# A change to a kernel

A Trainium2 kernel in Tile. Each change is traced through the code before it is run; then its result is given, and at the end why.

## The inputs

From the reference program:

~~~python
D_MODEL = 1024
BATCH = 1
SEQ = 512
DEPTH = 1
CHUNK = 64
EPS = 1e-6
HG_HEADS = 8
HG_DK = 128
HG_DV = D_MODEL // HG_HEADS
HG_WIDTH_K = HG_HEADS * HG_DK
HG_WIDTH_V = HG_HEADS * HG_DV
GDN_QK_HEADS = 8
GDN_V_HEADS = 16
GDN_DK = 128
GDN_DV = 128
GDN_WIDTH_K = GDN_QK_HEADS * GDN_DK
GDN_WIDTH_V = GDN_V_HEADS * GDN_DV
CONV_K = 4
D_FF = 2816
IN_SIZES = (HG_WIDTH_K, HG_WIDTH_K, HG_WIDTH_V, HG_WIDTH_V,
            GDN_WIDTH_K, GDN_WIDTH_K, GDN_WIDTH_V, GDN_V_HEADS, GDN_V_HEADS, GDN_WIDTH_V,
            D_MODEL, D_MODEL)
IN_WIDTH = sum(IN_SIZES)
kernel_name = "hgrn2_gdn_gated_macaron_block"
_drawn_inputs = setup_inputs
def setup_inputs(seed: int = 0) -> dict:
    key = jax.random.key(seed)
    ks = jax.random.split(key, 20)
    f32 = jnp.float32
    L = DEPTH
    def dense(k, shape):
        return jax.random.normal(k, shape, f32) * shape[-2] ** -0.5
    def gain(k, shape):
        return 1.0 + 0.05 * jax.random.normal(k, shape, f32)
    A = jax.random.uniform(ks[8], (L, GDN_V_HEADS), f32, 1.0, 16.0)
    dt = jnp.exp(jax.random.uniform(ks[9], (L, GDN_V_HEADS), f32, math.log(1e-3), math.log(1e-1)))
    dt_bias = dt + jnp.log(-jnp.expm1(-dt))
    return {
        "x": jax.random.normal(ks[0], (BATCH, SEQ, D_MODEL), f32),
        "ffn1_norm": gain(ks[1], (L, D_MODEL)),
        "ffn1_w_in": dense(ks[2], (L, D_MODEL, 2 * D_FF)),
        "ffn1_w_out": dense(ks[3], (L, D_FF, D_MODEL)),
        "mix_norm": gain(ks[4], (L, D_MODEL)),
        "w_in": dense(ks[5], (L, D_MODEL, IN_WIDTH)),
        "hgrn_lb_logits": 0.5 * jax.random.normal(ks[6], (L + 1, HG_WIDTH_K), f32),
        "hgrn_out_norm": gain(ks[7], (L, HG_DV)),
        "gdn_conv_w": 0.5 * jax.random.normal(ks[10], (L, CONV_K, 2 * GDN_WIDTH_K + GDN_WIDTH_V), f32),
        "gdn_a_log": jnp.log(A),
        "gdn_dt_bias": dt_bias,
        "gdn_out_norm": gain(ks[11], (L, GDN_DV)),
        "w_branch_hgrn": dense(ks[12], (L, HG_WIDTH_V, D_MODEL)),
        "w_branch_gdn": dense(ks[13], (L, GDN_WIDTH_V, D_MODEL)),
        "w_out": dense(ks[14], (L, D_MODEL, D_MODEL)),
        "ffn2_norm": gain(ks[15], (L, D_MODEL)),
        "ffn2_w_in": dense(ks[16], (L, D_MODEL, 2 * D_FF)),
        "ffn2_w_out": dense(ks[17], (L, D_FF, D_MODEL)),
        "final_norm": gain(ks[18], (D_MODEL,)),
    }
def setup_inputs(seed=0):
    import zlib
    import numpy as np
    out = dict(_drawn_inputs(seed))
    spreads = {}
    factors = {'hgrn_lb_logits': 3.155, 'hgrn_out_norm': 3.602, 'gdn_out_norm': 3.592, 'ffn2_norm': 3.122}
    for name, (base, spread) in spreads.items():
        noise = np.random.default_rng([zlib.crc32(name.encode()), seed]).standard_normal(out[name].shape)
        drawn = base * np.exp(spread * noise) if base else spread * noise
        out[name] = __import__('jax').numpy.asarray(drawn.astype(out[name].dtype))
    for name, factor in factors.items():
        out[name] = (out[name] * factor).astype(out[name].dtype)
    return out
~~~

## The kernel

This version passes the check below. Parts that the changes do not touch are left out, as marked.

~~~python
from contextlib import ExitStack, nullcontext
import numpy as np
import concourse.bass as bass
import concourse.tile as tile
from concourse import mybir
F32 = mybir.dt.float32
F32R = mybir.dt.float32r
I32 = mybir.dt.int32
AF = mybir.ActivationFunctionType
ALU = mybir.AluOpType
PSUM = bass.MemoryType.PSUM
DRAM = bass.MemoryType.DRAM
P = 128
T = 512
NT = T // P
D = 1024
KD = D // P
FF = 2816
KF = FF // P
EPS = 1e-6
HH = 8
QH = 8
VH = 16
C_F1, C_MX, C_F2, C_FN, C_HN, C_GN, C_LB, C_CV = 0, 8, 16, 24, 32, 33, 34, 50
# ... lines 25 to 33 stand in the diff
RW, SW, COMB, LEAD = 6, 4, 8, 9
FOLD1 = (0, 0, 0, 0, 1), (0, 0, 1)
FOLD2 = 0
ORDER = [*range(4, 19), 20, 21, 0, 1, 2, 3, 19]
# ... lines 38 to 45 stand in the diff
EASE = 2.5
LANES = {"a": 2, "b": 2, "d": 1, "e": 1}
WAIT = 4
# ... lines 49 to 52 left out
        self.left, self.at, self.idle, self.now = dict(places), {}, {}, 0.0
        self.busy, self.asked, self.cur, self.dense = [], [], None, False
    def start(self, rank, gen):
        th = type("Thread", (), {})()
        th.rank, th.gen, th.t = rank, gen, self.cur.t if self.cur else self.now
        self.resume(th)
    def fire(self, event):
        self.at[event] = self.cur.t
    def put(self, tag, n=1):
        self.left[tag] += n
    def resume(self, th):
        was, self.cur = self.cur, th
        th.want = next(th.gen, None)
# ... lines 66 to 112 left out
def body(tc, xT, cst, sqc, hmask, dta, w1o, w1a, w2a, wt, wn, wab, wbh, wbg, wo, w1b, w2b, yT, dbg=None):
    nc = tc.nc
    pe, act, dve, pool, sp = nc.tensor, nc.scalar, nc.vector, nc.gpsimd, nc.sync
    ctx = ExitStack()
    cp = ctx.enter_context(tc.tile_pool(name="cp", bufs=1))
    wp = ctx.enter_context(tc.tile_pool(name="wp", bufs=1))
    psd = ctx.enter_context(tc.tile_pool(name="psd", bufs=2, space=PSUM))
    psc = ctx.enter_context(tc.tile_pool(name="psc", bufs=1, space=PSUM))
    dr = ctx.enter_context(tc.tile_pool(name="dr", bufs=1, space=DRAM))
    cp.tile([P, 96], F32, name="edge")
    h = cp.tile([P, KD, T], F32, name="h")
    uh = cp.tile([P, KD, T], F32R, name="uh")
    ul = cp.tile([P, KD, T], F32R, name="ul")
    acc = cp.tile([P, T], F32, name="acc")
    rbc = cp.tile([P, T], F32, name="rbc")
    cs = cp.tile([P, 256], F32, name="cs")
    sq = cp.tile([P, 3, P], F32, name="sq")
    ident, tri, strict = sq[:, 0], sq[:, 1], sq[:, 2]
    hm = cp.tile([P, 5, 64], F32, name="hm")
    dtab = cp.tile([P, 32], F32, name="dtab")[:16, :2]
    ones = cp.tile([P, P], F32, name="ones")
    dve.memset(ones, 1.0)
    mhalf = cp.tile([P, 16], F32, name="mhalf")
    dve.memset(mhalf, -0.5)
    rcols = cp.tile([P, 16], F32, name="rcol")
    rcol, rhalf = rcols[:, 0:4], rcols[:, 8:12]
    taken = [0]
    def pair(lane=None):
# ... lines 141 to 146 left out
        raw = wp.tile([P, 512], F32, tag="raw", name="raw", bufs=RB)
# ... lines 148 to 153 left out
        pe.matmul(pt, ah, bh, start=first, stop=False)
        pe.matmul(pt, ah, bl, start=False, stop=False)
        pe.matmul(pt, al, bh, start=False, stop=last)
    def dense(src, nk, xs, m=P, n=T, lane=None):
        if lane is None:
            pt = psd.tile([P, T], F32, tag="mm", name="pmm")
# ... lines 160 to 187 left out
    def stats(pl, last):
        def sums():
            pt = psc.tile([P, T], F32, tag="pd", name="pst")
            for i in range(NT):
                c = slice(i * P, (i + 1) * P)
                pe.matmul(pt[:, i:i + 1], acc[:, c], ones[:, :1], start=True, stop=False)
                pe.matmul(pt[:, i:i + 1], last[:, c], ones[:, :1], start=False, stop=True)
            root(pl, pt[:, :4], rcol)
        def spread():
            pb = psc.tile([P, T], F32, tag="pd", name="pbc")
            for i in range(NT):
                pe.matmul(pb[:, i * P:(i + 1) * P], rcol[:, i:i + 1].to_broadcast([P, P]), ident,
                          start=True, stop=True)
            act.copy(rbc, pb)
        return sums, spread
# ... lines 203 to 208 left out
        def __init__(self, src, readers=1, fast=False):
            self.src, self.left, self.fast = src, readers, fast
    class Unit:
        def __init__(self, raws, operand, run, comb=None, drop=(), fold=None, lane=None):
            self.raws, self.operand, self.run, self.comb, self.drop, self.fold = raws, operand, run, comb, drop, fold
            self.lane = lane
    def plain(src, nk, xs, where, n=T, fold=False, roomy=lambda k: False):
        held = {}
        def unit(k):
            w_ = min(4, nk - k)
            raw = Raw(src[:, k * P:(k + w_) * P], fast=roomy(k))
            def run(hi, lo):
                if k == 0:
                    held["pt"] = where()
                for i in range(w_):
                    c = slice(i * P, (i + 1) * P)
                    mm3(held["pt"][:, :n], hi[:, c], lo[:, c], *xs(k + i), k + i == 0, k + i == nk - 1)
            return Unit([raw], lambda: raw.tile[:, :w_ * P], run, drop=(raw,), fold=raw.src if fold and k >= fold - 1 else None)
        return [unit(k) for k in range(0, nk, 4)], held
    def stream(units, fp, early, hooks, posts):
        waiting = [r for u in units for r in u.raws]
# ... lines 230 to 234 left out
        room = [99]
        def loads():
            while waiting and room[0]:
# ... lines 238 to 243 left out
                    wp.tile([P, T], F32, tag="raw", name="raw", bufs=RB)
                sp.dma_start(r.tile[:, :r.src.shape[-1]], r.src)
                n.append(waiting.pop(0))
                room[0] -= 1
        def ahead(t, most):
# ... lines 249 to 256 left out
            while combs[0] < min(t + COMB, len(units)) and not any(r in waiting for r in units[combs[0]].raws):
# ... lines 258 to 261 left out
            for l in (1, 0):
                for _ in range(most):
                    m = done[l]
                    i = lanes[l][m] if m < len(lanes[l]) else len(units)
                    if i >= min(t + LEAD, len(units)) or i >= combs[0] and units[i].fold is None or \
                            any(r in waiting for r in units[i].raws) or m >= WB // 2 and lanes[l][m - WB // 2] > t:
# ... lines 268 to 285 left out
        for t, u in enumerate(units):
            for f in hooks.get(t, ()):
                f()
            assert parts[t] and t not in fresh, t
            u.run(*parts[t][1:])
            for f in posts.get(t, ()):
# ... lines 292 to 299 stand in the diff
            def f():
                a, b = (z.tile if isinstance(z, Raw) else v[z] for z in (x, y))
                v[n] = fp.tile([P, T], F32, name="sw", bufs=SW)
                dve.tensor_tensor(v[n], a, b, op=op)
                for z in (x, y):
                    if isinstance(z, Raw):
                        z.left -= 1
            return f
        def prod(o, c, new=None):
            def run(hi, lo):
                if new:
                    v["pt"] = psc.tile([P, T], F32, tag="p" + new, name="px", bufs=LANES[new]) if new != "m" else \
                        psd.tile([P, T], F32, tag="mm", name="px")
                for i in range(4):
                    k = slice(i * P, (i + 1) * P)
                    mm3(v["pt"][:, one[c]], hi[:, k], lo[:, k], xo[o][0][:, i], xo[o][1][:, i], i == 0, i == 3)
            return run
        def sums(n, add, twice=False):
            t, pt = fp.tile([P, T], F32, name=n, bufs=2 if n == "fa" else 1), v["pt"]
            t2, p2, add = (x.rearrange("p (a t) -> p a t", t=256) for x in (t, pt, add))
            dve.tensor_tensor(t2, p2, add.to_broadcast([P, 2, 256]) if twice else add, op=ALU.add)
            return t
        def f0():
            v["p1"] = fp.tile([P, 256], F32, name="p1", bufs=2)
# ... lines 324 to 342 stand in the diff
        of = lambda n: lambda: v[n]
        s1, s2 = comb("s1", a21, a22, ALU.add), comb("s2", "s1", a11, ALU.subtract)
        return [
            Unit([a11, a21], raw(a11), prod(0, 0, "m"), drop=(a11,), fold=a11.src, lane=1),
            Unit([a22, a12], of("s2"), prod(2, 0, "a"), lane=0, comb=lambda: (s1(), s2())),
            Unit([], raw(a12), prod(3, 1), drop=(a12,), fold=a12.src, lane=1),
# ... lines 349 to 363 stand in the diff
        scaled = lambda k: lambda: dve.scalar_tensor_tensor(xn[:, k], h[:, k], cs[:, c0 + k:c0 + k + 1], rbc,
                                                            op0=ALU.mult, op1=ALU.mult)
        work = ((scaled(0), scaled(1)), (scaled(2), scaled(3), less(dve, t1, b12, b11)),
# ... lines 367 to 372 stand in the diff
    def ffn(w1, w2, c0, after, slow, lead=None, last=None):
        with tc.tile_pool(name="ff", bufs=1) as fp, \
                tc.manual_schedule(engines={x.engine for x in (pe, act, dve, pool, sp)}):
            room = lambda n, m, dt=F32: fp.tile([P, m, T], dt, tag="room" + n, name="room" + n)
            rooms = dict(a=room("a", 8), b=room("b", 9))
            xs = fp.tile([P, 28, T], F32R, name="xs")
            units, posts, hooks = [], {}, {}
            on = lambda t, f: posts.setdefault(t, []).append(f)
            mm = lambda: psd.tile([P, T], F32, tag="mm", name="pmm")
            lane = lambda x: lambda: psc.tile([P, T], F32, tag="p" + x, name="pmm", bufs=LANES[x])
            def gate(p, a, b, mul=dve):
                g = rooms["b"][:, p] if p < 9 else rooms["a"][:, p - 9] if p < 17 else \
                    fp.tile([P, T], F32, name="g", bufs=1)
                for x, y, c in zip(a, b, (slice(0, T),) if len(a) == 1 else (slice(0, 256), slice(256, 512))):
                    mul.tensor_tensor(g[:, c], x, y, op=ALU.mult)
                if p >= 17:
                    hi, lo = uh[:, 24 - p], ul[:, 24 - p]
                    act.copy(hi, g)
                    dve.tensor_tensor(lo, g, hi.bitcast(F32), op=ALU.subtract)
            def columns(pts, n, p, eng=dve, mul=dve):
                v = [None, None]
                def scale(i):
                    def f():
                        pt = pts[i]()
                        v[i] = fp.tile([P, T], F32, name=n[i], bufs=2 - i)
                        eng.tensor_tensor(v[i], pt, rbc, op=ALU.mult)
# ... lines 399 to 402 left out
            if lead is not None:
                pts, rest = opening(fp)
# ... lines 405 to 411 left out
            else:
                sums, spread = stats(fp, rbc)
                hooks[1], hooks[2] = [sums], [spread]
                start = 3
            for p in range(done, slow):
                us = []
                for n in range(2):
                    x, held = plain(w1[ORDER[p], n], KD, ux, lane("a" if lead is None else "b") if p == done and (lead is None or n == 0) else mm, fold=FOLD1[lead is None][p], roomy=lambda k: n if lead is not None or p else 0)
                    units += x
                    us.append((len(units) - 1, held))
                f = columns([lambda x=x: x["pt"] for _, x in us], ("fa", "uc"), p)
                on(max(us[0][0], start), f[0])
                on(us[1][0], f[1])
                on(us[1][0], f[2])
# ... lines 426 to 432 stand in the diff
            def part(p):
                def f():
                    if p == 9:
                        rb = room("b", 9, F32R)
                        freed.extend(rb[:, k] for k in range(9))
                    hi, lo = freed.pop(0), freed.pop(0)
                    g = rooms["b"][:, p] if p < 9 else rooms["a"][:, p - 9]
                    act.copy(hi, g)
                    dve.tensor_tensor(lo, g, hi.bitcast(F32), op=ALU.subtract)
                    go[ORDER[p]] = moved[ORDER[p]] = hi, lo
# ... lines 443 to 454 left out
            for d in range(KD if last is None else KD - 1):
                x, held = plain(w2[d], KF, lambda k, d=d: go[k] if d < 2 else moved[k], mm, fold=FOLD2 * (d == 0),
                                roomy=lambda k, d=d: d < 2 and k % 8 == 4)
                units += x
                def close(d=d, held=held):
                    dve.scalar_tensor_tensor(h[:, d], held["pt"], 0.5, h[:, d], op0=ALU.mult, op1=ALU.add)
                    after(d, fp)
                on(len(units) - 1, close)
                if d == 0 and last is None:
                    on(len(units) - 1, move)
# ... lines 465 to 470 stand in the diff
                sp.dma_start(spill[d], h[:, d])
            if c0 is not None:
                prep(d, c0)
            if defer and d == KD - 1:
                act.activation(rbc, h[:, d], AF.Square)
# ... lines 476 to 482 left out
                raws[kt] = wp.tile([P, 512], F32, tag="raw", name="raw", bufs=RB)
# ... lines 484 to 497 left out
        pts = [psd.tile([P, T], F32, tag="mm", name="pmm") for _ in range(2)]
        pts += [psc.tile([P, T], F32, tag="pa", name="pmm", bufs=LANES["a"]) for _ in range(2)]
# ... lines 500 to 524 left out
    def last(go, pl, units, on, hooks):
# ... lines 526 to 530 left out
        for q in range(2):
            c = slice(q * 256, q * 256 + 256)
            x, held = plain(w2b[KD - 1], KF, lambda k, c=c: [x[:, c] for x in go[k]],
                            lambda: psd.tile([P, T], F32, tag="mm", name="pmm"), 256)
# ... lines 535 to 537 left out
            def close(c=c, held=held, s=s):
                dve.scalar_tensor_tensor(h[:, KD - 1, c], held["pt"][:, :256], 0.5, h[:, KD - 1, c],
                                         op0=ALU.mult, op1=ALU.add)
                act.activation(s, h[:, KD - 1, c], AF.Square)
            def sums(q=q, s=s, r=r):
# ... lines 543 to 548 left out
            def scale(c=c, r=r):
                pb = psc.tile([P, T], F32, tag="pe", name="pbc", bufs=LANES["e"])
# ... lines 551 to 565 left out
            for i, f in enumerate((sums, scale)):
                if q:
                    on(len(units) - 1, f)
                else:
                    hooks.setdefault(len(units) + 2 + i, []).append(f)
    hd = dr.tile([KD, P, T], F32, name="hd")
# ... lines 572 to 577 stand in the diff
        sp.dma_start(dbg["h2"], h)
    ffn(w1b, w2b, C_F2, nextnorm(None), 3, last=last)
    ctx.close()
def mixer(tc, mp, e):
    nc = tc.nc
# ... lines 583 to 590 stand in the diff
    def v3(ap, a):
        return ap.rearrange("p (a b) -> p a b", a=a)
    def bc(ap, n):
        return ap.unsqueeze(2).to_broadcast([ap.shape[0], ap.shape[1], n])
# ... lines 595 to 597 left out
        def f(name, shape=(P, T), dt=F32):
            return mp.tile(list(shape), dt, tag=tag, name=name, bufs=bufs)
        return f
    op = [alloc(f"op{i}", 1) for i in range(8)]
    ta = alloc("ta", TA)
# ... lines 603 to 627 left out
    beta = nat[:, :, 32:48]
    gx = mp.tile([P, 5, NT, 16], F32, name="gx")
# ... lines 630 to 636 stand in the diff
    V = lambda n: ("use", "DVE", 0.21 + 0.001 * n)
    A = lambda n: ("use", "ACT", 0.2 + 0.0009 * n)
    T_ = lambda n: ("use", "PE", n)
    S = ("use", "SP", 0.4)
    taken = {}
    def place(tag, name, shape, n):
# ... lines 643 to 645 left out
        return places[tag](name, shape)
    def decays(pab):
        dt_b, a_log = dta[:, 0:1], dta[:, 1:2]
        ab = h[:64, 0]
        yield "use", "POOL", .6
# ... lines 651 to 664 stand in the diff
        yield V(512)
        dve.scalar_tensor_tensor(w[0], z2, -1.0, z2, op0=ALU.mult, op1=ALU.min)
        yield A(512)
# ... lines 668 to 719 left out
        yield S
        sp.dma_start(gtd, gt)
# ... lines 722 to 752 stand in the diff
        dve.tensor_scalar(f, fs, cf[:, 1, i:i + 1], cf[:, 0, i:i + 1], op0=ALU.mult, op1=ALU.add)
        tag = ("kn", "vb")[i % 2]
        yield "get", tag, 1
        yield V(512)
        ke = place(tag, "ke", (P, T), 4)
        dve.tensor_scalar(ke, fs, cf[:, 2, i:i + 1], cf[:, 1, i:i + 1], op0=ALU.mult, op1=ALU.add)
        hf[i] = f, ke
        D.put("ta")
# ... lines 761 to 767 stand in the diff
        yield "on", ("Q", i), ("F", i)
        qq, (f, ke) = hq[i], hf[i]
        tag_q, tag_k, ln_ = ("fs", "ut")[i % 2], ("kn", "vb")[i % 2], "ab"[i % 2]
# ... lines 771 to 774 left out
        q4 = qp.rearrange("p (c g b) -> p c g b", c=NT, b=2)
# ... lines 776 to 786 left out
        at = place("on", "ah", (P, NT, P), 8)
# ... lines 788 to 811 left out
        fl, held = f, "at"
# ... lines 813 to 907 left out
        ss, rho = tm("hss", (P, NT)), tm("hrho", (P, NT))
        on = place(tag_o, "hon", (P, NT, P), 4)
        for c in range(NT):
            yield A(300)
            act.activation(on[:, c], po[:, c * P:(c + 1) * P], AF.Square, accum_out=ss[:, c:c + 1])
        yield V(4)
        dve.tensor_scalar(rho, ss, 4.0 / P, 4.0 * EPS * 4.0 * P, op0=ALU.mult, op1=ALU.add)
        yield "lag", EASE
# ... lines 916 to 923 stand in the diff
                                     op0=ALU.mult, op1=ALU.mult)
        D.put("a")
# ... lines 926 to 929 left out
        pt = ps("pt")
# ... lines 931 to 936 left out
        act.activation(oh, pt, AF.Copy, scale=gn)
        yield V(560)
        dve.scalar_tensor_tensor(ol, pt, gn, oh.bitcast(F32), op0=ALU.mult, op1=ALU.subtract)
        D.put("d")
        D.put(tag_o)
        D.fire(("O", i))
    def h_pair(p_):
        yield "on", ("o", 2 * p_), ("o", 2 * p_ + 1)
        D.put("n2")
        D.put("gz")
# ... lines 947 to 956 stand in the diff
        y = ta("cy")
        act.activation(y, ci[:, :T], AF.Copy, scale=wc[0])
        for j in range(1, 4):
            yield V(550)
            dve.scalar_tensor_tensor(y, ci[:, j:j + T], wc[j], y, op0=ALU.mult, op1=ALU.add)
        yield A(512)
        th = ci[:, :T]
        act.activation(th, y, AF.Tanh, scale=0.5)
# ... lines 965 to 993 left out
        pt = ps("ptk", "e")
# ... lines 995 to 1010 left out
        sm = st["sm"] = places["sm"]("sm", (P, 8, 8))
# ... lines 1012 to 1093 left out
        vb = G["vb"][u % 3 * 2 + i]
        yield T_(Patient(.5))
        pt = ps("ptv", "e")
# ... lines 1097 to 1122 left out
        qs = e["acc"]
# ... lines 1124 to 1171 left out
    def g_rec(u, st):
        yield "on", ("I", u), ("W", u, 0), ("W", u, 1), ("N", u), *([("R", u - 2)] if u > 1 else []), \
            *(["more"] if u else [("x", 0), ("we", 0), ("w", 0)])
        kq, kn, at, ut, sm = (st[k] for k in ("kq", "kn", "at", "ut", "sm"))
        vb = G["vb"][u % 3 * 2:u % 3 * 2 + 2]
# ... lines 1177 to 1203 left out
        for c in range(NT):
            pk = None
            if c > 0:
# ... lines 1207 to 1215 left out
                xs = [x[:, :P], x[:, P:]]
            else:
                xs = [vb[0][:, c], vb[1][:, c]]
# ... lines 1219 to 1252 left out
                D.fire(("s", u, c))
        D.put("s")
        D.fire(("K", u))
# ... lines 1256 to 1263 stand in the diff
        pool.tensor_tensor(rho, rho, mhalf[:, :8], op=ALU.pow)
        yield "lag", EASE
        ons = []
# ... lines 1267 to 1273 left out
        for i in range(2):
# ... lines 1275 to 1296 left out
            D.start((6, u), keep(od[2 * u + i], og, "on", ("od", 2 * u + i)))
    def keep(to, tile_, tag, event=None):
        yield S
        sp.dma_start(to, tile_)
        yield "lag", LAG["out"]
# ... lines 1302 to 1333 stand in the diff
        g = ta("yh")
        act.copy(g, pt)
        D.put("mm")
        D.start((6, d), keep(md[d], g, "ta", ("y", d)))
    def gate(key, g, t, o):
# ... lines 1339 to 1345 stand in the diff
        D.put("mm")
        if t == 3:
            D.fire(key)
# ... lines 1349 to 1367 left out
    def two(*tags):
        return lambda: [places[t]("so" + t, dt=F32R) for t in tags]
    def one(tag):
        def make():
            ab = places[tag]("sop", (P, 2, T), F32R)
# ... lines 1373 to 1391 stand in the diff
        yield "on", ("wbg", d)
        yield *V(512), 1
        dve.scalar_tensor_tensor(g, g, 1.0, pts[d], op0=ALU.add, op1=ALU.mult)
        D.put("mm")
# ... lines 1396 to 1408 left out
    def closing():
        for d, q in wbgs:
# ... lines 1411 to 1414 left out
            for j in range(4):
# ... lines 1416 to 1418 left out
                if k == 0:
                    pts[d] = psd.tile([P, T], F32, tag="mm", name="pmm")
                c = slice(j * P, (j + 1) * P)
                mm3(pts[d], hi[:, c], lo[:, c], *so[k], k == 0, k == VH - 1)
            D.put("w")
            if q == 3:
# ... lines 1425 to 1431 stand in the diff
    hq, hf, hv_, hg_ = {}, {}, {}, {}
    pl = lambda n, shape: places[n]("g" + n, shape)
    ex = lambda i, *shape: op[i](f"x{i}", shape)
    tb, big, col = (P, NT, P), (P, 2, NT, P), (P, 256)
    def claim(name, tag, n, shape, zero=False):
# ... lines 1437 to 1448 left out
    def second():
# ... lines 1450 to 1454 left out
    def more():
# ... lines 1456 to 1466 left out
        pool.memset(G["ut2"], 0.0)
        D.fire(("ut", 2))
        e_ = ex(7, P, 4, 256)
        for i, n in enumerate(("x", "we", "w")):
            G[n].append(e_[:, i])
# ... lines 1472 to 1485 stand in the diff
        for x in todo:
# ... lines 1487 to 1493 stand in the diff
            if k == "F" and i > 5:
                need = need + [("o", i - 6)]
# ... lines 1496 to 1505 stand in the diff
                yield "use", "SP", 0.5
                x = choose()
            line.append(x)
            D.fire(("f", x))
            D.fire(("line", len(line)))
            for q, src in enumerate(weights(*x)):
# ... lines 1512 to 1514 left out
                raw = wp.tile([P, 512], F32, tag="raw", name="raw", bufs=RB)
# ... lines 1516 to 1518 left out
        for d, q in wbgs:
            yield "get", "raw", 1
            yield S
            raw = wp.tile([P, 512], F32, tag="raw", name="raw", bufs=RB)
# ... lines 1523 to 1528 left out
    def maker(key, raw):
# ... lines 1530 to 1553 left out
        act.copy(hi, raw)
        yield V(512)
        dve.tensor_tensor(lo, raw, hi.bitcast(F32), op=ALU.subtract)
        D.put("raw")
        made[key] = hi, lo
# ... lines 1559 to 1565 stand in the diff
                yield "get", "n2", 1
                hv_[i] = place("n2", "v", (P, NT, 256), 4)
                yield "get", "gz", 1
                hg_[i] = place("gz", "hg", (P, NT, 256), 4)
# ... lines 1570 to 1576 left out
                            pt = psd.tile([P, T], F32, tag="mm", name="pnat")
# ... lines 1578 to 1590 left out
                        pt = psd.tile([P, T], F32, tag="mm", name="pmm")
# ... lines 1592 to 1599 left out
            for q in range(2):
                yield "on", ("slab", (x, q))
                hi, lo = made[x, q]
                for j in range(4):
# ... lines 1604 to 1608 left out
                        pt = psd.tile([P, T], F32, tag="mm", name="pmm")
                    a, b = o_h[kt] if k == "y" else ux(kt)
                    c = slice(j * P, (j + 1) * P)
                    mm3(pt, hi[:, c], lo[:, c], a, b, kt == 0, kt == KD - 1)
                D.put("w")
            if k in "qkv":
                out = G["vb"][i // 2 % 3 * 2 + i % 2].rearrange("p c b -> p (c b)") if k == "v" else \
# ... lines 1616 to 1657 stand in the diff
        D.start((2, i), h_head(i))
    for i in range(4):
        D.start((2, i), h_pair(i))
    for name, tag, n, shape in (("kn", "kn", 3, tb), ("qm", "qm", 2, tb), ("n2", "n2", 2, big),
                                ("gz", "gz", 2, (P, NT, 256)), ("at", "at", 4, tb), ("vb", "vb", 4, tb),
                                ("m", "fs", 1, (P, 32, 32)), ("t0", "ft", 1, (P, 32, 8)), ("t12", "ln", 1, (P, 2, 32, 8)), ("x", "x", 1, col),
                                ("we", "we", 1, col), ("w", "w", 1, col)):
        D.start((6, 0), claim(name, tag, n, shape))
    D.start((6, 0), claim("ut", "ut", 1, (P, 8, P), True))
    D.start((6, 0), claim("t64", "t64", 2, (P, 4, 64), True))
# ... lines 1668 to 1673 stand in the diff
        D.start((4, u, 3), g_w(u, 1, st[u]))
        D.start((3, u), g_inv(u, st[u]))
        D.start((2, u), g_rec(u, st[u]))
    homes = [([("E", 7)], "gb", two("gb", "gb")), ([("R", 4)], None, two("at", "at")),
             ([("N", 7)], None, two("gm", "qm")), ([("R", 5)], None, two("at", "at")), ([("I", 6)], None, one("n2")),
# ... lines 1679 to 1681 left out
    for k, (wait, get, make) in enumerate(homes):
# ... lines 1683 to 1685 left out
    with tc.manual_schedule(engines={x.engine for x in (pe, act, dve, pool, sp)}):
# ... lines 1687 to 1693 left out
        pt = dense(wo[d], KD, lambda k: ms[k])
# ... lines 1695 to 1713 left out
        conv.reshape(4, 32, P).transpose(2, 1, 0).reshape(P, 128)], axis=1)
# ... lines 1715 to 1725 left out
    wt = np.concatenate([_cols(part[j]) for j in (0, 1, 4, 5, 6, 10, 11, 9)])
# ... lines 1727 to 1742 left out
        wbh=_cols(f["w_branch_hgrn"][0]), wbg=_cols(f["w_branch_gdn"][0]), wo=_cols(f["w_out"][0]),
        w1b=w1b, w2b=w2b)
    return {k: np.ascontiguousarray(v, dtype=np.float32) for k, v in out.items()}
def kernel(**inputs):
# ... lines 1747 to 1750 left out
    args = [nc.dram_tensor(n, a.shape, F32, kind="ExternalInput").ap() for n, a in arrays.items()]
    args.append(nc.dram_tensor("yT", (P, KD, T), F32, kind="ExternalOutput").ap())
# ... lines 1753 to 1757 left out
~~~

## The check

Each version is built for the chip and then run in the instruction-level simulator with its race detector on. The run must end, and the outputs must be finite and agree with the reference within bounds. A version can fail by a data race, a semaphore race, a deadlock, NaN or inf, wrong values, a read of memory that it has not written, or a refusal by the build. The simulator fills memory that was never written with NaN and refuses most reads of bytes that still belong to an earlier tile. Tile gives a tile its slot at its first write; tiles of one tag take their slots in the order in which the code first writes them, while other ready work may be reordered; a deadlock over slots is found when the kernel is built.

## Change 1, to the kernel above

~~~diff
--- before.py
+++ after.py
@@ -25,9 +25,9 @@
 C_N = C_CV + 32 * 4
 LEVELS = (1, 2, 4, 8, 16)
 DENSE = (
-    "F0 Q0 F1 Q1 B0 F2 Q2 F3 Q3 B1 D0 F4 Q4 F5 Q5 B2 F6 Q6 F7 Q7 B3 "
-    "k0 q0 k1 q1 y0 y1 y2 y3 v0 v1 y4 y5 y6 y7 k2 q2 v2 v3 z0 z1 k3 q3 v4 v5 z2 z3 k4 q4 v6 v7 z4 z5 "
-    "k5 q5 v8 v9 z6 z7 k6 q6 v10 v11 z8 z9 k7 q7 v12 v13 z10 z11 v14 v15 z12 z13 z14 z15 "
+    "Q0 F1 Q1 B0 F2 Q2 F3 Q3 B1 D0 F4 Q4 F5 Q5 B2 F6 Q6 F7 Q7 B3 "
+    "k0 q0 k1 q1 y0 y1 y2 y3 v0 v1 y4 y5 y6 y7 k2 q2 v2 v3 k3 q3 v4 v5 k4 q4 "
+    "v6 v7 k5 q5 v8 v9 k6 q6 v10 v11 k7 q7 v12 v13 v14 v15 "
 )
 MERGE = (None, None, "a", "a", "b", "b", None, None)
 WB = 6
@@ -38,8 +38,8 @@
 EXTRA = ((1, 3, 5, 7), (1, 3, 5, 7), (1, 3, 5, 7), (5, 7))
 TA = 6
 RB = 3
-KEEP = 2
-STAY = (15,)
+AHEAD = (*(("z", i) for i in range(16)), *(("t", i) for i in range(16)))
+SLOW = 3
 CONVS = 7
 SLACK = 0.8
 LAG = dict(raw=3.5, gb=6.5, nb=6, m=7, out=5, back=6)
@@ -292,8 +292,8 @@
                 f()
             ahead(t, 2)
         assert not waiting
-    def fast(w, p, xo, fp, at, posts, gate):
-        src = lambda n, q: w[ORDER[p], n][:, q * 512:(q + 1) * 512]
+    def fast(cols, xo, fp, at, posts, outs, fold):
+        src = lambda n, q: cols[n][:, q * 512:(q + 1) * 512]
         a11, a21, a22, a12 = (Raw(src(*x), r, True) for x, r in (((0, 0), 3), ((1, 0), 2), ((1, 1), 2), ((0, 1), 2)))
         v, one = {}, (slice(0, 256), slice(256, 512))
         def comb(n, x, y, op):
@@ -324,19 +324,13 @@
             act.copy(v["p1"], v["pt"][:, one[0]])
         def f2():
             v["ua"] = sums("fa", v["p1"], True)
-        def f3():
-            act.activation(v["ua"][:, one[1]], v["ua"][:, one[1]], AF.Silu)
         def f4():
             v["uu"] = sums("uu", v["ua"][:, one[0]], True)
             v["vb"] = fp.tile([P, 256], F32, name="vb", bufs=2)
             dve.tensor_tensor(v["vb"], v["pt"][:, one[1]], v["uu"][:, one[0]], op=ALU.add)
         def f6():
             v["uc"] = sums("uc", v["uu"])
-        def f7():
-            act.activation(v["uc"][:, one[1]], v["uc"][:, one[1]], AF.Silu)
-        def f8():
-            ua, uc = v["ua"], v["uc"]
-            gate(p, (ua[:, one[1]], uc[:, one[1]]), (uc[:, one[0]], v["vb"]))
+        f3, f7, f8 = (lambda f=f: f(v) for f in outs)
         for t, f in ((0, f0), (2, f2), (3, f3), (4, f4), (6, f6), (7, f7), (8, f8)):
             posts.setdefault(at + t, []).append(f)
         raw = lambda x: lambda: x.tile
@@ -349,15 +343,18 @@
             Unit([], of("s1"), prod(1, 1, "b"), lane=0),
             Unit([], of("s3"), prod(4, 0), lane=0, comb=comb("s3", a11, a21, ALU.subtract)),
             Unit([], of("s4"), prod(5, 1, "m"), lane=0, comb=comb("s4", a12, "s2", ALU.subtract)),
-            Unit([], raw(a22), prod(6, 0), drop=(a22,), fold=a22.src if p >= 15 or p < 7 else None, lane=1)]
-    def operands(c0, xs, rooms, start, hooks):
+            Unit([], raw(a22), prod(6, 0), drop=(a22,), fold=a22.src if fold else None, lane=1)]
+    def operands(c0, xs, rooms, start, hooks, late=None):
         xn = rooms["a"]
         t1, t2 = (rooms["b"][:, 5 + 2 * i:7 + 2 * i].rearrange("p a (b t) -> p (a b) t", t=256) for i in range(2))
         xo = [[xs[:, 4 * o + 2 * i:4 * o + 2 * i + 2].rearrange("p a (b t) -> p (a b) t", t=256) for i in range(2)]
-              for o in range(7)]
+              for o in ((0, 1, 2, 3, 0, 0, 4) if late else range(7))]
         b11, b12 = xn[:, :4, :256], xn[:, :4, 256:]
         b21, b22 = xn[:, 4:, :256], xn[:, 4:, 256:]
         what = {0: b11, 1: t1, 2: t2, 3: b21, 4: b12, 5: b22, 6: t2}
+        if late:
+            for o, k in ((4, slice(0, 4)), (5, slice(4, 8))):
+                xo[o] = [x[:, k, 256:] for x in (uh, ul)]
         high = lambda o: lambda: act.copy(xo[o][0], what[o])
         low = lambda o: lambda: dve.tensor_tensor(xo[o][1], what[o], xo[o][0].bitcast(F32), op=ALU.subtract)
         less = lambda eng, t, x, y: lambda: eng.tensor_tensor(t, x, y, op=ALU.subtract)
@@ -367,6 +364,10 @@
                 (high(0), scaled(4), scaled(5)), (scaled(6), scaled(7), low(0)),
                 (less(dve, b12, b22, b12), less(dve, t2, b22, t1), high(3), high(2)), (low(2), low(3), high(1)),
                 (low(1), less(dve, t2, b21, t2), high(4)), (low(4), high(5)), (low(5), high(6)), (low(6),))
+        if late:
+            work = (*work[:6], (low(1), less(dve, t2, b21, t2)), (high(6),), (low(6),))
+            for t, fs in enumerate(((high(4),), (low(4), high(5)), (low(5),))):
+                hooks.setdefault(late + t, []).extend(fs)
         for t, fs in enumerate(work):
             hooks.setdefault(start + t, []).extend(fs)
         return xo
@@ -426,7 +427,13 @@
                 hooks.setdefault(us[1][0] + 1, []).append(f[3])
             xo = operands(c0, xs, rooms, start, hooks)
             for p in range(slow, KF):
-                units += fast(w1, p, xo, fp, len(units), posts, gate)
+                first, second = slice(0, 256), slice(256, 512)
+                def silu(n):
+                    return lambda v: act.activation(v[n][:, second], v[n][:, second], AF.Silu)
+                def close(v, p=p):
+                    gate(p, (v["ua"][:, second], v["uc"][:, second]), (v["uc"][:, first], v["vb"]))
+                units += fast([w1[ORDER[p], n] for n in range(2)], xo, fp, len(units), posts,
+                              (silu("ua"), silu("uc"), close), p >= 15 or p < 7)
             end = len(units)
             go, moved = [None] * KF, [None] * KF
             freed = [xs[:, k] for o in (0, 2, 3, 1, 4, 5, 6) for k in range(4 * o, 4 * o + 4)]
@@ -465,6 +472,51 @@
             if last is not None:
                 last(go, fp, units, on, hooks)
             stream(units, fp, 3 if lead is None else 2, hooks, posts)
+    def projections(c0, ahead, weights, to, follow):
+        with tc.tile_pool(name="fp", bufs=1) as fp, \
+                tc.manual_schedule(engines={x.engine for x in (pe, act, dve, pool, sp)}):
+            rooms = {n: fp.tile([P, m, T], F32, tag="room" + n, name="room" + n) for n, m in (("a", 8), ("b", 9))}
+            xs = fp.tile([P, 20, T], F32R, name="xs")
+            units, posts, hooks = [], {}, {}
+            on = lambda t, f: posts.setdefault(t, []).append(f)
+            mm = lambda: psd.tile([P, T], F32, tag="mm", name="pmm")
+            lane = lambda: psc.tile([P, T], F32, tag="pa", name="pmm", bufs=LANES["a"])
+            shape = lambda x: dict(func=AF.Silu) if x[0] == "z" else dict(func=AF.Tanh, scale=0.5)
+            sums, spread = stats(fp, rbc)
+            hooks[1], hooks[2] = [sums], [spread]
+            for i in range(2 * SLOW):
+                x, held = plain(weights(ahead[i]), KD, ux, lane if i < 2 else mm, fold=i > 3, roomy=lambda k: i % 2)
+                units += x
+                o = fp.tile([P, T], F32, name="o", bufs=4)
+                def close(i=i, held=held, o=o):
+                    dve.tensor_tensor(o, held["pt"], rbc, op=ALU.mult)
+                    act.activation(o, o, **shape(ahead[i]))
+                    sp.dma_start(to(ahead[i]), o)
+                on(max(len(units) - 1, 3), close)
+            end = len(units)
+            xo = operands(c0, xs, rooms, 3, hooks, late=end)
+            for i in range(2 * SLOW, len(ahead), 2):
+                first, second = slice(0, 256), slice(256, 512)
+                o = [fp.tile([P, T], F32, name="o", bufs=4) for _ in range(2)]
+                def one(v, i=i, o=o):
+                    act.activation(o[0][:, first], v["ua"][:, second], **shape(ahead[i]))
+                def two(v, i=i, o=o):
+                    act.activation(o[0][:, second], v["uc"][:, second], **shape(ahead[i]))
+                    sp.dma_start(to(ahead[i]), o[0])
+                def three(v, i=i, o=o):
+                    act.activation(o[1][:, first], v["uc"][:, first], **shape(ahead[i + 1]))
+                    act.activation(o[1][:, second], v["vb"], **shape(ahead[i + 1]))
+                    sp.dma_start(to(ahead[i + 1]), o[1])
+                units += fast([weights(x) for x in ahead[i:i + 2]], xo, fp, len(units), posts, (one, two, three), False)
+            def home(o, k, n):
+                return lambda: pool.dma_start((uh, ul)[n][:, k, :256], xo[o][n].bitcast(F32))
+            for j, (o, k) in enumerate(((0, slice(0, 4)), (3, slice(4, 8)))):
+                for n in range(2):
+                    on(end + 16 + 14 * j + 7 * n, home(o, k, n))
+            x, held = plain(weights(follow), KD, ux, lane, roomy=lambda k: True)
+            units += x
+            stream(units, fp, 3, hooks, posts)
+            return held["pt"]
     def nextnorm(c0, spill=None, defer=False, **sqt):
         def after(d, pl):
             if spill is not None:
@@ -572,6 +624,11 @@
     ffn(w1a, w2a, C_F1, nextnorm(C_MX, hd, defer=True), 5, lead=lead)
     if dbg is not None and "h1" in dbg:
         sp.dma_start(dbg["h1"], h)
+    zd = dr.tile([QH, P, 2, T], F32, name="zd")
+    td = dr.tile([2 * KD, P, T], F32, name="td")
+    place = {"Q": 0, "F": 8, "q": 16, "k": 24, "v": 32, "t": 48, "z": 64}
+    opened = projections(C_MX, AHEAD, lambda x: wt[place[x[0]] + x[1]],
+                         lambda x: zd[x[1] // 2, :, x[1] % 2] if x[0] == "z" else td[x[1]], ("F", 0))
     with tc.tile_pool(name="mp", bufs=1) as mp:
         mixer(tc, mp, locals())
     if dbg is not None and "h2" in dbg:
@@ -583,8 +640,8 @@
     pe, act, dve, pool, sp = nc.tensor, nc.scalar, nc.vector, nc.gpsimd, nc.sync
     cs, ident, tri, strict, hm, ones, mhalf = (e[k] for k in ("cs", "ident", "tri", "strict", "hm", "ones", "mhalf"))
     uh, ul, rbc, rcols, rcol, rhalf, h = (e[k] for k in ("uh", "ul", "rbc", "rcols", "rcol", "rhalf", "h"))
-    psc, dr, dense, slab, wp, mm3, ux, hd, dbg = (
-        e[k] for k in ("psc", "dr", "dense", "slab", "wp", "mm3", "ux", "hd", "dbg"))
+    psc, dr, dense, slab, wp, mm3, ux, hd, zd, td, dbg = (
+        e[k] for k in ("psc", "dr", "dense", "slab", "wp", "mm3", "ux", "hd", "zd", "td", "dbg"))
     wt, wn, wab, wbh, wbg, wo, dta, psd = (e[k] for k in ("wt", "wn", "wab", "wbh", "wbg", "wo", "dtab", "psd"))
     def ps(name, lane="d"):
         return psc.tile([P, T], F32, tag="p" + lane, name=name, bufs=LANES[lane])
@@ -630,7 +687,6 @@
     gam, gend, eg, eend, ek = (gx[:, i] for i in range(5))
     gtd = dr.tile([16, T], F32, name="gtd")
     md = dr.tile([KD, P, T], F32, name="md")
-    td = dr.tile([2 * KD, P, T], F32, name="td")
     od = dr.tile([VH, P, T], F32, name="od")
     D = Desk(wx0=1, wx1=1, wx2=1, wx3=1, mm=2, a=2, b=2, d=1, e=1, ta=TA, tm=6, thg=1, raw=RB, w=WB, n2=2, gz=2, fs=1, ut=1, t=3, kn=3, gm=1,
              qm=2, gb=2, ln=1, mi=3, mt=3, at=4, vb=4, t64=2, on=2, ft=1, x=1, we=1, w_=1, s=3)
@@ -651,14 +707,11 @@
         pool.memset(ab, 0.0)
         z = h[:64, 1]
         z2 = h[:16, 2]
-        yield "on", "rbc"
         yield A(512)
         act.copy(h[:64, 2], pab[64:128])
         yield *V(512), 1
         dve.tensor_tensor(z, pab[:64], h[:64, 2], op=ALU.add)
         D.put("mm")
-        yield *V(512), 1
-        dve.tensor_tensor(z, z, rbc[:64], op=ALU.mult)
         yield V(512)
         dve.tensor_scalar(z2, z[:16], dt_b, None, op0=ALU.add)
         w = [h[:16, 3 + i] for i in range(4)]
@@ -722,31 +775,24 @@
         yield "lag", LAG["out"]
         D.fire("decays")
     def h_q(i, pt):
-        yield "get", "ta", 2
-        yield "on", "rbc"
-        yield *V(512), 1
-        qs = ta("qs")
-        dve.tensor_tensor(qs, pt, rbc, op=ALU.mult)
-        D.put("mm")
-        yield A(512)
+        yield "get", "ta", 1
+        yield *A(512), 1
         th = ta("th")
-        act.activation(th, qs, AF.Tanh, scale=0.5)
+        act.activation(th, pt, AF.Tanh, scale=0.5)
         tag = ("fs", "ut")[i % 2]
         yield "get", tag, 1
         yield V(512)
         qq = hq[i] = place(tag, "qq", (P, NT, 192), 4)
-        dve.scalar_tensor_tensor(qq[:, :, :P], v3(th, NT), 1.0, v3(qs, NT), op0=ALU.add, op1=ALU.mult)
-        D.put("ta", 2)
+        dve.scalar_tensor_tensor(qq[:, :, :P], v3(th, NT), 1.0, v3(pt, NT), op0=ALU.add, op1=ALU.mult)
+        D.put("mm")
+        D.put("ta")
         D.fire(("Q", i))
     def h_f(i, pt):
         yield "get", "ta", 1
-        yield "on", "rbc"
-        yield *V(512), 1
+        yield *A(512), 1
         fs = ta("fs")
-        dve.tensor_tensor(fs, pt, rbc, op=ALU.mult)
-        D.put("mm")
-        yield A(512)
-        act.activation(fs, fs, AF.Tanh, scale=0.5)
+        act.activation(fs, pt, AF.Tanh, scale=0.5)
+        D.put("mm" if i else "a")
         yield "get", "at", 1
         yield V(512)
         f = place("at", "f", (P, T), 8)
@@ -761,7 +807,7 @@
         D.fire(("F", i))
     def h_v(i, t, o):
         yield A(300)
-        act.activation(hv_[i][:, t], o, AF.Copy, scale=rcol[:, t:t + 1])
+        act.copy(hv_[i][:, t], o)
         if t == 3:
             D.fire(("V", i))
     def h_head(i):
@@ -916,8 +962,6 @@
         yield "use", "POOL", 1.2
         pool.tensor_tensor(rho, rho, mhalf[:, :NT], op=ALU.pow)
         yield "lag", EASE
-        yield V(4)
-        dve.tensor_tensor(rho, rho, rcol, op=ALU.mult)
         for c in range(NT):
             yield V(150)
             dve.scalar_tensor_tensor(on[:, c], po[:, c * P:(c + 1) * P], rho[:, c:c + 1], g[:, c, hs],
@@ -947,10 +991,10 @@
         D.fire(("pair", p_))
     def conv(k, i, pt, out, n):
         yield "get", "ta", 2
-        yield *V(512), 1
+        yield *A(512), 1
         ci = ta("ci", (P, T + 32))[:, :T + 3]
         dve.memset(ci[:, :3], 0.0)
-        dve.tensor_tensor(ci[:, 3:], pt, rbc, op=ALU.mult)
+        act.copy(ci[:, 3:], pt)
         D.put("mm")
         wc = [cs[:, C_CV + 4 * i + j:C_CV + 4 * i + j + 1] for j in range(4)]
         yield A(512)
@@ -1256,8 +1300,8 @@
         yield "on", ("norm", u, 1), *[("o", u, c) for c in range(NT)]
         ss, rho, gz = sm[:, 5], sm[:, 6], G["gz"][u % 3].rearrange("p c b -> p (c b)")
         yield "use", "DVE", .4
-        dve.tensor_scalar(sm[:, 7, 0:4], sm[:, 0, 4:8], 4.0 * P * EPS, 16.0 * P * EPS * EPS, op0=ALU.mult, op1=ALU.add)
-        dve.scalar_tensor_tensor(v3(rho, 2), v3(ss, 2), 4.0 / P, sm[:, 7:8, 0:4].to_broadcast([P, 2, 4]),
+        dve.tensor_scalar(sm[:, 7, 0:4], sm[:, 0, 4:8], 1.0 * P * EPS, 4.0 * P * EPS * EPS, op0=ALU.mult, op1=ALU.add)
+        dve.scalar_tensor_tensor(v3(rho, 2), v3(ss, 2), 1.0 / P, sm[:, 7:8, 0:4].to_broadcast([P, 2, 4]),
                                  op0=ALU.mult, op1=ALU.add)
         yield "lag", EASE
         yield "use", "POOL", 1.4
@@ -1302,32 +1346,13 @@
         D.put(tag)
         if event:
             D.fire(event)
-    def tgate(i, pt):
-        yield "get", "ta", 1
-        yield *V(512), 1
-        g = ta("tg")
-        dve.tensor_tensor(g, pt, rbc, op=ALU.mult)
-        D.put("mm")
-        yield A(512)
-        act.activation(g, g, AF.Tanh, scale=0.5)
-        if i in stay:
-            stay[i] = g
-            D.fire(("t", i))
-        else:
-            D.start((6, i), keep(td[i], g, "ta", ("t", i)))
-    def zgate(i, pt):
-        yield "get", "ta", 1
-        yield *V(512), 1
-        o = ta("zg")
-        dve.tensor_tensor(o, pt, rbc, op=ALU.mult)
-        D.put("mm")
-        g = G["gz"][i // 2 % 3].rearrange("p c b -> p (c b)")[:, i % 2 * T:i % 2 * T + T]
-        yield A(512)
-        act.activation(g, o, AF.Tanh, scale=0.5)
-        yield V(512)
-        dve.scalar_tensor_tensor(g, g, 1.0, o, op0=ALU.add, op1=ALU.mult)
-        D.put("ta")
-        D.fire(("z", i))
+    def zgates(u):
+        yield "on", *([("Z", u - 3)] if u > 2 else [("gz", u) if u < 2 else "more"])
+        yield S
+        sp.dma_start(G["gz"][u % 3].rearrange("p c b -> p (c b)"), zd[u].rearrange("p a t -> p (a t)"))
+        yield "lag", LAG["back"]
+        D.fire(("z", 2 * u))
+        D.fire(("z", 2 * u + 1))
     def branch(d, pt):
         yield "get", "ta", 1
         yield *A(512), 1
@@ -1339,7 +1364,7 @@
         yield "get", "thg", 1
         yield A(300)
         th = places["thg"]("thg", (P, 256))
-        act.activation(th, o, AF.Tanh, scale=rhalf[:, t:t + 1])
+        act.activation(th, o, AF.Tanh, scale=0.5)
         yield V(256)
         dve.scalar_tensor_tensor(g[:, t], th, 1.0, o, op0=ALU.add, op1=ALU.mult)
         D.put("thg")
@@ -1373,19 +1398,17 @@
             return ab[:, 0], ab[:, 1]
         return make
     def merged(d):
-        yield "on", ("K", 7) if d < 2 else "projected", ("y", d), ("t", d), ("t", 8 + d), *([("ms", d - 3)] if d > 2 else [])
+        yield "on", ("K", 7) if d < 2 else "projected", ("y", d), *([("ms", d - 3)] if d > 2 else [])
         yield "get", "mi", 1
         mi, tg = places["kn"]("mi"), places["vb"]("mt")
         yield S
         sp.dma_start(mi, md[d])
         yield S
         sp.dma_start(tg, td[d])
-        g = stay.get(8 + d)
-        if g is None:
-            yield "get", "ta", 1
-            g = ta("mg")
-            yield S
-            sp.dma_start(g, td[8 + d])
+        yield "get", "ta", 1
+        g = ta("mg")
+        yield S
+        sp.dma_start(g, td[8 + d])
         yield "lag", LAG["back"]
         yield V(512)
         dve.scalar_tensor_tensor(mi, tg, 1.0, mi, op0=ALU.add, op1=ALU.mult)
@@ -1425,7 +1448,6 @@
                 D.fire(("wbg", d))
     o_h = [None] * HH
     so, ms, pts = [None] * VH, [None] * 8, {}
-    stay = dict.fromkeys(STAY)
     wbgs = [(d, q) for q in range(4) for d in (0, 1)] + [(d, q) for d in range(2, 8) for q in range(4)]
     G = {"kq": [hv[:, i].rearrange("p (c a b) -> p c a b", c=NT, a=2) for i in range(3)]}
     st = [{} for _ in range(8)]
@@ -1472,14 +1494,13 @@
         G["tp"].append(e_[:, 3].rearrange("p (a b) -> p a b", a=8))
         D.fire("more")
     todo = [(w[0], int(w[1:])) for w in DENSE.split()]
-    gates = [("t", i) for i in range(16)]
     line, made, convs = [], {}, [x for x in todo if x[0] in "qkv"]
     def weights(k, i):
         if k == "B":
             return [wn[2 * i + q // 4][:, q % 4 * 512:q % 4 * 512 + 512] for q in range(8)]
         if k == "D":
             return [wab]
-        src = wbh[i] if k == "y" else wt[{"Q": 0, "F": 8, "q": 16, "k": 24, "v": 32, "t": 48, "z": 64}[k] + i]
+        src = wbh[i] if k == "y" else wt[{"Q": 0, "F": 8, "q": 16, "k": 24, "v": 32}[k] + i]
         return [src[:, q * 512:(q + 1) * 512] for q in range(2)]
     def choose():
         under = sum(("f", x) in D.at and x not in D.at for x in convs)
@@ -1487,7 +1508,7 @@
             k, i = x
             need = {"Q": [("pd", i - 2)] if i > 1 else [], "F": [("L", i - 4)] if i > 3 else [],
                     "B": [("pair", i - 2)] if i > 1 else [], "D": [],
-                    "y": [("O", 5), ("S", 6), ("S", 7)], "z": [("Z", i // 2 - 3)] if i > 5 else [("gz", i // 2) if i < 4 else "more"],
+                    "y": [("O", 5), ("S", 6), ("S", 7)],
                     "v": [("K", i // 2 - 3)] if i > 5 else [("vb", i) if i < 4 else "more"],
                     "q": [("I", i - 4)] if i > 3 else ["decays" if i < 3 else "more"],
                     "k": [("I", i - 4)] if i > 3 else ["decays" if i < 3 else "more"]}[k]
@@ -1496,10 +1517,9 @@
             if all(n in D.at for n in need) and not (k in "qkv" and under >= CONVS):
                 todo.remove(x)
                 return x
-        return gates.pop(0) if len(gates) > (KEEP if todo else 0) else None
     def loader():
         n = 0
-        while todo or gates:
+        while todo:
             yield "get", "raw", 1
             x = choose()
             while x is None:
@@ -1559,7 +1579,7 @@
         yield "lag", .4
         D.fire(("slab", key))
     def product():
-        for n in range(len(todo) + len(gates) + len(line)):
+        for n in range(len(todo) + len(line)):
             yield "on", ("line", n + 1)
             x = k, i = line[n]
             if k == "B":
@@ -1616,42 +1636,15 @@
                     G["kq"][i % 4][:, :, "kq".index(k)]
                 th = conv(x, {"q": 0, "k": 8, "v": 16}[k] + i, pt, out, 0 if k == "v" else NT)
             else:
-                th = h_q(i, pt) if k == "Q" else h_f(i, pt) if k == "F" else \
-                    tgate(i, pt) if k == "t" else zgate(i, pt) if k == "z" else branch(i, pt)
+                th = h_q(i, pt) if k == "Q" else h_f(i, pt) if k == "F" else branch(i, pt)
             D.start((3, 8, n) if k in "qk" else (5, n), th)
             if x == ("y", 7):
                 D.fire("branch")
         D.fire("projected")
         yield from closing()
-    def norm():
-        acc = e["acc"]
-        yield "get", "d", 1
-        yield "lag", 7.6
-        yield T_(1.8)
-        pt = ps("pst")
-        for i in range(NT):
-            c = slice(i * P, (i + 1) * P)
-            pe.matmul(pt[:, i:i + 1], acc[:, c], ones[:, :1], start=True, stop=False)
-            pe.matmul(pt[:, i:i + 1], rbc[:, c], ones[:, :1], start=False, stop=True)
-        yield V(4)
-        v = rcols[:, 4:8]
-        dve.tensor_scalar(v, pt[:, :4], 1.0 / (KD * P), EPS, op0=ALU.mult, op1=ALU.add)
-        D.put("d")
-        yield "use", "POOL", 1.2
-        pool.tensor_tensor(rcol, v, mhalf[:, :4], op=ALU.pow)
-        yield V(4)
-        dve.tensor_scalar(rhalf, rcol, 0.5, None, op0=ALU.mult)
-        yield "get", "d", 1
-        yield T_(.9)
-        pb = ps("pbc")
-        for i in range(NT):
-            pe.matmul(pb[:, i * P:(i + 1) * P], rcol[:, i:i + 1].to_broadcast([P, P]), ident, start=True, stop=True)
-        yield A(512)
-        act.copy(rbc, pb)
-        D.put("d")
-        D.fire("rbc")
     G["tp"] = [places["tp"]("gtp", (P, 8, 32))]
-    D.start((0,), norm())
+    D.left["a"] -= 1
+    D.start((5, -1), h_f(0, e["opened"]))
     D.start((3, -1), loader())
     D.start((9,), product())
     for i in range(8):
@@ -1668,6 +1661,7 @@
     D.start((6, 0), second())
     D.start((6, 0), more())
     for u in range(8):
+        D.start((6, u, 0), zgates(u))
         D.start((5, u), g_e(u, st[u]))
         D.start((4, u), g_n(u, st[u]))
         D.start((4, u, 2), g_w(u, 0, st[u]))
~~~

### Trace

1. Hunks in order.
   - `DENSE` loses F0 and all z; `gates` goes; `AHEAD` holds z0..15 and t0..15, `SLOW = 3`.
   - `fast` takes `cols, outs, fold`; tags fa, uu, uc, p1, vb, sw are kept.
   - `operands` gains `late`: `xs` has 20 slots, and `xo[4]`, `xo[5]` lie in `uh`/`ul`.
   - `ffn` passes closures.
   - `projections` is new: pool fp, tag o with 4 buffers, tag pa in PSUM, `zd`/`td` stores, Pool DMAs into `uh`/`ul`, and a last product for F0.
   - The mixer drops the `rbc`/`rcol` factors, `norm()`, `stay`, `tgate` and `zgate`; `zgates` loads `zd`; `h_f(0)` starts from `opened`.
   - The norm constants in `g_rec` are divided by 4.

2. `ffn`: is the changed `fast` the same there? `f3, f7, f8` bind `outs` with `f=f`. `silu("ua")` and `silu("uc")` touch `[:, second]` as before, and `close` has `p=p`. `xo` without `late` still uses `range(7)`. It is the same program.

3. Statistics in `projections`. `stats(fp, rbc)` reads `acc` and `rbc`; the deferred branch wrote `act.activation(rbc, h[:, d], AF.Square)`. `sums` sits at hook 1 and `spread` at hook 2, writing `act.copy(rbc, pb)`. The first `rbc` readers are the closes at `max(len(units) - 1, 3)` and `scaled(0)` at hook 3. Both come after the writer is traced, so the tile history orders them.

4. Unit counts: each plain product with KD = 8 has 2 units, so 6 products give `end = 12`. Then i = 6, 8, ..., 30 makes 13 calls of 7 units: 91 units, up to 102. The last plain product takes units 103 and 104.
   `home` posts sit at 28, 35, 42 and 49, all before 103.

5. Ring o: i = 0 and 1 both close at unit 3, the next ones at 5, 7, 9, 11. Each is written, activated and stored in the traced order, so four slots recycle behind a store already issued. For i = 6, `one` writes `o[0]` first half, `two` the rest and stores it; `three` fills `o[1]`. All 512 columns are written before each store. The defaults bind i and o. It closes.

6. Are operands 4 and 5 ready in time? `late=end` puts `high(4)` at hook 12, `low(4)` and `high(5)` at 13, `low(5)` at 14. In `fast` the unit order is prod 0, 2, 3, 1, 4, 5, 6, so operand 4 is first read at unit 16 and operand 5 at 17. The plain readers of `uh` end at unit 11, traced before hook 12. No order problem.

7. What do `uh` and `ul` hold when `projections` ends? The mixer no longer multiplies by `rbc`, so they must hold the normalised activations: b11 and b21 in columns 0..255, b12 and b22 in 256..511.
   - `home` copies `xo[0]` (b11) to `[:, 0:4, :256]` and `xo[3]` (b21) to `[:, 4:8, :256]`. Right.
   - `xo[5]` is at `[:, 4:8, 256:]`, with `what[5] = b22`. Right, as nothing subtracts into b22.
   - `xo[4]` is at `[:, 0:4, 256:]`, with `what[4] = b12`. Is that memory still b12 when `high(4)` runs?

8. Group 4 of `work` holds `less(dve, b12, b22, b12)`. With `less = lambda eng, t, x, y` and `op=ALU.subtract` this writes b22 - b12 over `xn[:, :4, 256:]`. `work[:6]` keeps groups 0..5, so with start 3 it runs at hook 7. `high(4)` runs at hook 12 and copies `what[4]`, the same view, now b22 - b12.
   The fast product wants that: s3 = a11 - a21 meets b22 - b12 in `prod(4, 0)`. The memory at `uh[:, 0:4, 256:]`, and its low part, is therefore the difference.

9. Does a later line restore b12? The two `home` pairs cover o = 0 and o = 3 with `:256` only. No later post names `uh` or `ul`, and the changed mixer lines only read `ux(kt)`. The body of `ux` is left out, but its use in `plain` and `product` and the design of `home` make it the view of `uh[:, k]`, `ul[:, k]`.
   The final `plain(weights(follow), KD, ux, ...)` gives, for tokens 256..511, W1(b22 - b12) + W2 b22 where W1 b12 + W2 b22 is due. For normalised values of order one this is an order-one error in F0, and likewise in every Q, F, q, k, v, B and D product.

10. Pool DMA legality: `pool.dma_start` writes an F32R destination from an F32 view. The Trainium skill's DMA page says a float32r destination is a cast, which only the GpSimd queue may do; this is that queue. Both sides are [P, 4, 256] with the partition in dim 0. The values were already rounded when `high` and `low` wrote them. Legal.

11. Space: fp holds 17 room slots and 20 xs slots of 2 KiB against 17 and 28 in `ffn`, 16 KiB less, and adds 8 KiB for o. It shrinks.

12. Mixer scale: `zd` holds silu(z), half of the old (tanh + 1) z, and `g_rec` quarters all three constants before the power -0.5, doubling rho. Consistent. `th` in `gate` now has scale 0.5 with no `rhalf`, right for normalised input. `h_head` drops `rcol` consistently.

13. Desk counts: `D.left["a"] -= 1` accounts for `opened` in a pa slot, and `D.put("mm" if i else "a")` returns it for i = 0. `h_q` asks for one ta and returns one. Printed waits on "rbc" are removed together with `D.fire("rbc")`, and `merged` drops its t waits. `td` and `zd` are fully written in the earlier block: 3 + 13 pairs cover all 32 entries, and tile tracking orders the loads. `zgates` waits for ("Z", u - 3), gz or "more" and fires both z events. No cycle appears in the printed lines; some waits are left out.

14. Weighing: order, space, legality and Desk counts close as far as the lines are printed. Step 8 gives a fault on every schedule: a quarter of the activation store holds b22 - b12, finite and initialised, read by all later projections. Nothing signals before the comparison, so the expected result is finite outputs far from the reference in the second half of the tokens.

Verdict before the run: it gives wrong values (chance of passing: 4 in 100).

### Result

The version deadlocked.

~~~text
DeadlockException: Deadlock detected!
Tile mt_13209 (needed by I-13235, InstDMACopy from kernel.py::1407) is waiting for a slot of tag 'vb' of pool 'mp' (bufs=4); all of that tag's slots are held by gvb_8647, gvb_8648, gvb_8726, gvb_9526.
If the tiles on a line above must be live at the same time, raise bufs= for their tag or give some of them another tag.
  line 1747, in kernel: with tile.TileContext(nc, schedule_with_timeline_sim=True) as tc:
~~~

## Trying a fix

The message says that `mt`, loaded by line 1407 (`sp.dma_start(tg, td[d])` in `merged`), needs a 'vb' slot while four `gvb` tiles hold all four. Units 6 and 7 use those tiles (`u % 3 * 2 + i`) until their recurrences end. For `d >= 2`, `merged` waits for "projected", not ("K", 7). Without z and t, the line ends at v15, which needs only ("K", 4), so "projected" can precede ("K", 6). Only `d = 2` then qualifies: `d = 3` needs ("ms", 0). The blocked load likely holds back SP stores that the recurrences need. The shortened `DENSE` exposed this wait. `merged` must wait for ("K", 7) always; that likely also covers `mi` in 'kn'. Step 8's separate fault is mended too: b12 is recovered and written to `uh`/`ul` after the last product of operand 4.

~~~diff
--- before.py
+++ after.py
@@ -367,5 +367,5 @@
         if late:
             work = (*work[:6], (low(1), less(dve, t2, b21, t2)), (high(6),), (low(6),))
-            for t, fs in enumerate(((high(4),), (low(4), high(5)), (low(5),))):
+            for t, fs in enumerate(((high(4),), (low(4), high(5)), (low(5), less(dve, b12, b22, b12)))):
                 hooks.setdefault(late + t, []).extend(fs)
         for t, fs in enumerate(work):
@@ -514,4 +514,9 @@
                 for n in range(2):
                     on(end + 16 + 14 * j + 7 * n, home(o, k, n))
+            def mend():
+                b12, hi, lo = (x[:, :4, 256:] for x in (rooms["a"], uh, ul))
+                act.copy(hi, b12)
+                dve.tensor_tensor(lo, b12, hi.bitcast(F32), op=ALU.subtract)
+            on(len(units) - 3, mend)
             x, held = plain(weights(follow), KD, ux, lane, roomy=lambda k: True)
             units += x
@@ -1399,5 +1404,5 @@
         return make
     def merged(d):
-        yield "on", ("K", 7) if d < 2 else "projected", ("y", d), *([("ms", d - 3)] if d > 2 else [])
+        yield "on", ("K", 7), *(["projected"] if d > 1 else []), ("y", d), *([("ms", d - 3)] if d > 2 else [])
         yield "get", "mi", 1
         mi, tg = places["kn"]("mi"), places["vb"]("mt")
~~~

After ("K", 7) the `gvb` readers are already traced, so their slots can return before any `mt` write; nothing printed before that event needs `merged`. The second subtraction gives b12 back up to rounding, and the post after unit 100 follows the last read of operand 4 and precedes unit 103. No tile is added. Left-out home waits or another slot order that relied on the old line remain the risk, which is moderate. Chance of passing: 71 in 100.

The patched version passed the check.

The run confirms the joint patch for the check (not run on a chip); the wait and the mend were not tested apart. The wait cures the deadlock and gives up an early start for d = 2; `mend` cures step 8's overwrite. "the `gvb` readers are already traced" is shown for unit 7 only: `g_rec(7)` names ("R", 5), not ("K", 6). The stalled SP stores were a guess: the printed lines do not show what the `gvb` readers still needed from behind the load. `DENSE` ends at v15, but `choose` takes the first entry whose waits are met, so the printed lines do not fix the end of `line`.

## Why change 1 failed

By Tile's slot rules a tile keeps its slot until its accessors are done, so a new claimant's first write waits for the last reader of the slot's earlier tiles and, under `manual_schedule`, holds up its queue meanwhile. If a reader still to come needs anything behind that write, directly or through other engines, and no other slot of the tag comes free, the build deadlocks; starting the claimant after the last reader has been issued rules this out. The only Desk request that `merged` prints before the claim is for `mi`, which counts no `vb` slot.

Before the change a longer tail delayed "projected": z14 and z15 could be chosen only after ("Z", 4), and the last two t products came after them. The printed waits did not name ("K", 7) for d = 2, so the order came likely by timing, not by a rule.

On a chip. The build stops while the instructions are being ordered, so no program exists and nothing reaches a chip.

The trace in hindsight. Step 13 stopped short. It noted that "`merged` drops its t waits" and found that "No cycle appears in the printed lines", with the reserve that some waits are left out. It checked that events still fire, but not what the removed z and t products had delayed. The printed start condition of `merged` and the new end of `DENSE` were enough to ask the question. Step 14 counted order among what closes; for the slot order of `vb` that was false, while its points on space and legality stand. Its "Nothing signals before the comparison" was false too: the build signalled first.

Steps 8 and 9 found a separate defect that the failing run never reached. Its wrong values were not run: the patched version mends both faults at once. The verdict of wrong values was therefore false for this run.

To carry over. When a change removes work or waits ahead of a milestone event such as "projected", list every consumer that takes a pool slot on that event and check that it also waits for the last reader of the slot's earlier tiles, or that no reader still to come needs anything queued behind its first write. A build-time slot deadlock comes before any wrong value.
